# A change to a kernel

A Trainium2 kernel in Tile. Each change is traced through the code before it is run; then its result is given, and at the end why.

## The inputs

From the reference program:

~~~python
D_MODEL = 2048
BATCH = 1
SEQ = 256
DEPTH = 1
N_HEADS = 16
HEAD_DIM = D_MODEL // N_HEADS
N_KV_GROUPS = 4
GROUP_SIZE = N_HEADS // N_KV_GROUPS
Q_DIM = N_HEADS * HEAD_DIM
KV_DIM = N_KV_GROUPS * HEAD_DIM
CMP_LEN = 32
CMP_STRIDE = 16
SEL_BLOCK = 64
SEL_TOPN = 16
WINDOW = 512
Q_BLOCK = 64
SSM_CH = D_MODEL
SSM_GROUP = 16
SSM_NGROUPS = SSM_CH // SSM_GROUP
SSM_STATE = 64
DT_MIN = 1e-3
DT_MAX = 1e-1
D_FF = 4 * D_MODEL
EPS = 1e-6
NEG = -1e30
BIG = 1e6
PROJ_WIDTHS = [Q_DIM, KV_DIM, KV_DIM, KV_DIM, KV_DIM, KV_DIM, KV_DIM,
               3 * N_HEADS, SSM_CH, 2 * D_MODEL]
PROJ_COLS = sum(PROJ_WIDTHS)
PROJ_SPLITS = [int(v) for v in np.cumsum(PROJ_WIDTHS)[:-1]]
kernel_name = "hybrid_nsa_s5_gated_block"
~~~

The reference program's inputs, by name, type and shape:

~~~text
x: float32 [1, 256, 2048]
c: float32 [1, 2048]
w_ada: float32 [1, 2048, 12288]
b_ada: float32 [1, 12288]
g_mix: float32 [1, 2048]
w_in: float32 [1, 2048, 11312]
w_ck1: float32 [1, 32, 128, 128]
w_ck2: float32 [1, 128, 128]
pe_ck: float32 [1, 32, 128]
w_cv1: float32 [1, 32, 128, 128]
w_cv2: float32 [1, 128, 128]
pe_cv: float32 [1, 32, 128]
a_re: float32 [1, 128, 64]
a_im: float32 [1, 128, 64]
log_dt: float32 [1, 128]
b_re: float32 [1, 128, 64, 16]
b_im: float32 [1, 128, 64, 16]
c_re: float32 [1, 128, 16, 64]
c_im: float32 [1, 128, 16, 64]
d_skip: float32 [1, 2048]
w_glu: float32 [1, 2048, 2048]
b_glu: float32 [1, 2048]
w_out: float32 [1, 2048, 2048]
g_mlp: float32 [1, 2048]
w_up: float32 [1, 2048, 8192]
w_down: float32 [1, 8192, 2048]
g_final: float32 [2048]
~~~

## The kernel

This version passes the check below. Parts that the changes do not touch are left out, as marked.

~~~python
from contextlib import ExitStack
import numpy as np
import concourse.bass as bass
import concourse.tile as tile
from concourse import mybir
from concourse._compat import with_exitstack
FT = mybir.dt.float32
FR = mybir.dt.float32r
I32 = mybir.dt.int32
AF = mybir.ActivationFunctionType
OP = mybir.AluOpType
AX = mybir.AxisListType
D = 2048
SEQ = 256
NH = 16
HD = 128
EPS = 1e-6
MAGIC = 12582912.0
C_Q, C_KC, C_KS, C_VS, C_KW, C_VW, C_GT, C_SSM, C_GA, C_GB = (
    0, 2048, 3072, 3584, 4096, 4608, 5120, 5168, 7216, 9264)
A_SH1, A_SC1, A_GT1, A_SH2, A_SC2, A_GT2 = (i * D for i in range(6))
RAW, HI, LO = 4, 3, 3
SPLIT = 2
ADA2 = [0, 16, 16, 16, 32, 16]
ADA_PE = (0, 1, 3, 4, 5)
SCAN_END = 0.4
ATTN_WAIT = 5
AS0, AS1 = 2, 13
FIN_GAP = 2
LD0, LD1, P10, P11, P1N, IDLE = 8, 12, 12, 8, 69, 3
J_P1, J_P1C = 1, 0
J_PROJ, J_GLU, J_OUT, J_UP, J_DOWN = 1, 1, (1, 2), 1, (1, 2)
UP_WAIT = 6
U2_AHEAD = 2
ST = 3
CM0, CM1 = 3, 12
EM0, EM1, U0, U1, KI = 1, 7, 9, 11, 12
STK = 0
XL, XO = 1, 0
YL = 3
NORM = 1
TB0, TB1 = 4, 20
CY = (1, 2, 1)
LD2, PB, P1A = 52, 40, 38
CL0, CL1 = -30, -5
W_GB, W_GLU, W_OUT = (2, 16), (6, 10), (8, 0)
SQD = 2
YS = 6
VA, VB, VC = 2, 8, 10
KX = 20
IDLE2 = 2
KY = 0
CHUNKS = [(0, 2), (2, 4), (4, 8), (8, 12), (12, 16)]
LEAD, TAIL = 1, 3
PASS = (2, 3, 0, 1)
def constants():
    m = np.zeros((128, 464), np.float32)
    m[:, 0:128] = np.eye(128, dtype=np.float32)
    causal = np.where(np.arange(128)[None, :] <= np.arange(128)[:, None], 0.0, -1e30)
    end = np.arange(16) * 16 + 31
    ok0 = (end[None, :] <= np.arange(128)[:, None]) & (np.arange(16) < 15)[None, :]
    ok1 = (end[None, :] <= 128 + np.arange(128)[:, None]) & (np.arange(16) < 15)[None, :]
    m[:, 128:144] = np.where(ok0, 0.0, -1e30)
    m[:, 144:272] = causal
    m[:, 272:400] = causal
    m[:, 400:416] = np.where(ok1, 0.0, -1e30)
    m[:, 416:432] = ok0
    m[:, 432:448] = ok1
    m[0::32, 448] = 1.0
    m[:, 449] = 1.0
    return m
@with_exitstack
def block_kernel(ctx, tc, cst_in, x, c, w_ada, b_ada, g_mix, w_in, w_ck1, w_ck2, pe_ck,
                 w_cv1, w_cv2, pe_cv, a_re, a_im, log_dt, b_re, b_im, c_re, c_im, d_skip,
                 w_glu, b_glu, w_out, g_mlp, w_up, w_down, g_final, out):
    nc = tc.nc
    V, A, PE = nc.vector, nc.scalar, nc.tensor
    cp = ctx.enter_context(tc.tile_pool(name="const", bufs=1))
    rp = ctx.enter_context(tc.tile_pool(name="regions", bufs=1))
    wp = ctx.enter_context(tc.tile_pool(name="weights", bufs=1))
    sp = ctx.enter_context(tc.tile_pool(name="staging", bufs=1))
    pp_ = ctx.enter_context(tc.tile_pool(name="psum", bufs=1, space=bass.MemoryType.PSUM))
    dp = ctx.enter_context(tc.tile_pool(name="scratch", bufs=1, space=bass.MemoryType.DRAM))
    def bank(tag):
        return pp_.tile([128, 512], FT, tag=tag, name=tag)
    def pair_bank():
        return pp_.tile([128, 2, 512], FT, tag="T12", name="T12")
    def stage():
        return sp.tile([128, 512], FT, tag="st", name="st", bufs=ST)
    def big4():
        return sp.tile([128, 1024], FT, tag="s4", name="s4", bufs=2)
    def region(tag, n):
        return rp.tile([128, n], FT, tag=tag, name=tag)
    def scratch(name, shape):
        return dp.tile(shape, FT, tag=name, name=name)
    def fr(ap):
        return ap.bitcast(FR)
    def copy(out, in_, scale=1.0):
        A.activation(out=out, in_=in_, func=AF.Copy, scale=scale)
    def tt(out, a, b, op):
        V.tensor_tensor(out=out, in0=a, in1=b, op=op)
    def ts(out, a, s1, op1, s2=None, op2=None):
        if s2 is None:
            V.tensor_scalar(out=out, in0=a, scalar1=s1, scalar2=None, op0=op1)
        else:
            V.tensor_scalar(out=out, in0=a, scalar1=s1, scalar2=s2, op0=op1, op1=op2)
    def stt(out, a, s, b, op0, op1):
        V.scalar_tensor_tensor(out=out, in0=a, scalar=s, in1=b, op0=op0, op1=op1)
    def split(src, hi, lo):
        copy(hi, src)
        tt(lo, src, hi.bitcast(FT), OP.subtract)
    cst = cp.tile([128, 464], FT, name="cst")
    ident = cst[:, 0:128]
# ... lines 114 to 120 left out
    cols1 = cp.tile([128, 128], FT, name="cols1")
    cols2 = cp.tile([128, 64], FT, name="cols2")
    gmix_c, bada_c = cols1[:, 16:32], cols1[:, 32:128]
    gmlp_c, bglu_c, dskip_c, gfin_c = (cols2[:, 16 * i:16 * i + 16] for i in range(4))
    cond = cp.tile([128, 16], FT, name="cond")
    s1 = cp.tile([128, 16], FT, name="s1")
    sh1 = cp.tile([128, 16], FT, name="sh1")
    ada2 = cp.tile([128, 64], FT, name="ada2")
    gt1_c, sh2_c, sc2_c, gt2_c = (ada2[:, 16 * i:16 * i + 16] for i in range(4))
    s2 = cp.tile([128, 16], FT, name="s2")
    hb = cp.tile([128, 16], FT, name="hb")
    rbc = cp.tile([128, 256], FT, name="rbc")
    lam = cp.tile([128, 2, 64], FT, name="lam")
    l2r = cp.tile([128, 64], FT, name="l2r")
    l2i = cp.tile([128, 2, 64], FT, name="l2i")
    gates = cp.tile([128, 2, 48], FT, name="gates")
    small = cp.tile([128, 8], FT, name="small")
    ru = region("RU", 8192)
    uh = fr(ru[:, 0:4096]).rearrange("p (k t) -> p k t", k=16)
    ul = fr(ru[:, 4096:8192]).rearrange("p (k t) -> p k t", k=16)
    rx = region("RX", 16384)
    xT = rx[:, 0:4096].rearrange("p (k t) -> p k t", k=16)
    part = [rx[:, 4096 + 2048 * g:6144 + 2048 * g] for g in range(4)]
    tmp = rx[:, 12288:16384]
    rb = [region("RB0", 4096), region("RB1", 4096)]
    rs = region("RS", 4096)
    d_xT = scratch("d_xT", [128, 16, 256])
    d_kc = scratch("d_kc", [128, 64])
# ... lines 149 to 157 left out
    now = [0]
    def defer(n, fn):
        later.setdefault(now[0] + n, []).append(fn)
    def raw_tile():
        return wp.tile([128, 1024], FT, tag="raw", name="raw", bufs=RAW)
    def hi_tile():
        return wp.tile([128, 1024], FR, tag="hi", name="hi", bufs=HI)
    def lo_tile():
        return wp.tile([128, 1024], FR, tag="lo", name="lo", bufs=LO)
    class Unit:
        joint = lo_first = False
        def __init__(self, srcs, run, gemm=True, xprep=None, width=1024):
            self.srcs, self.do, self.gemm, self.xprep, self.width = srcs, run, gemm, xprep, width
        def load(self):
            self.raw = raw_tile()
            for view, src in self.srcs:
                nc.sync.dma_start(out=view(self.raw), in_=src)
        def prep(self):
            if self.gemm:
                w = self.width
                self.hi = hi_tile()[:, :w]
                copy(self.hi, self.raw[:, :w])
        def prep_lo(self):
            if self.gemm:
                w = self.width
                self.lo = lo_tile()[:, :w]
                tt(self.lo, self.raw[:, :w], self.hi.bitcast(FT), OP.subtract)
            if self.xprep:
                self.xs = self.xprep()
    def run_units(bgs):
# ... lines 188 to 193 left out
        def run_next():
            u = ready.pop(0)
            u.do(u)
        for i, u in enumerate(units):
# ... lines 198 to 204 left out
            if u.gemm:
                ready.append(u)
                while len(ready) > SPLIT or any(r.joint for r in ready[:-1]):
                    run_next()
            else:
# ... lines 210 to 216 left out
            for b in bgs:
                if b["start"] <= i:
                    if b.get("tick"):
                        span, at = b["end"] - b["start"] + 1, i - b["start"] + 1
                    else:
                        b.setdefault("from", count - 1)
                        span, at = max(1, gemms[min(b["end"], n - 1)] - b["from"]), count - b["from"]
                    want = min(b["total"], -(-b["total"] * at // span))
                    while b["done"] < want:
# ... lines 226 to 233 left out
        for i in sorted(later):
            for fn in later.pop(i):
                fn()
    def gemm_pass(src, col0, kts, ncol, k_first, k_last, xs, banks, finish, xprep=None, halves=None,
                  joint=1):
        per = 1024 // ncol
        nb = ncol // 256
        made, held = {}, []
        out_units = []
        def src_of(kt0):
            if halves is None:
                if per == 1:
                    return [(lambda r: r, src[kt0 * 128:(kt0 + 1) * 128, col0:col0 + ncol])]
                v = src[kt0 * 128:(kt0 + per) * 128, col0:col0 + ncol].rearrange("(k p) n -> p k n", p=128)
                return [(lambda r: r.rearrange("p (k n) -> p k n", k=per), v)]
            return [((lambda r, j=j: r[:, 512 * j:512 * j + 512]),
                     src[kt0 * 128:(kt0 + 1) * 128, h:h + 512]) for j, h in enumerate(halves)]
        def run(u, kt0):
            if kt0 == kts[0]:
                made["b"] = [bank(t) for t in banks]
            held.append((u, kt0))
            end = kt0 + per - 1 == kts[-1]
            if not end and len(kts) // per - kts.index(kt0) // per <= joint:
                return
            for j in range(ncol // 128):
                o = made["b"][j // 2][:, (j % 2) * 256:(j % 2) * 256 + 256]
                for w, k0 in held:
                    for t in range(per):
                        kt = k0 + t
                        xh, xl = w.xs if w.xprep else (xs[0][:, kt, :], xs[1][:, kt, :])
                        at = slice(t * ncol + j * 128, t * ncol + j * 128 + 128)
                        first, last = kt == kts[0], kt == kts[-1]
                        PE.matmul(out=o, lhsT=w.hi[:, at], rhs=xh, start=first and j % 2 == 0, stop=False,
                                  skip_group_check=True)
                        PE.matmul(out=o, lhsT=w.hi[:, at], rhs=xl, start=False, stop=False, skip_group_check=True)
                        PE.matmul(out=o, lhsT=w.lo[:, at], rhs=xh, start=False, stop=last, skip_group_check=True)
                if end and j % 2 == 1:
                    finish(j // 2, made["b"][j // 2])
            held.clear()
        for kt0 in kts[::per]:
            units_kt = Unit(src_of(kt0), lambda u, k=kt0: run(u, k),
                            xprep=(lambda k=kt0: xprep(k)) if xprep else None)
            units_kt.joint = joint > 1 and kt0 + per - 1 == kts[-1]
            out_units.append(units_kt)
        return out_units
    BA = ["A0", "A1", "A2", "A3"]
    chunks = CHUNKS
    def four_k(off, t0, n=256):
        return [(lambda r: r.rearrange("p (k n) -> p k n", k=4),
                 w_ada[0, t0 * 128:(t0 + 4) * 128, off:off + n].rearrange("(k p) n -> p k n", p=128))]
    def matvec4(ps, raw, t0):
        r = raw.rearrange("p (k n) -> p k n", k=4)
        for t in range(4):
            q = 32 * t
            PE.matmul(out=ps[q:q + 32, :], lhsT=cond[:, t0 + t:t0 + t + 1].to_broadcast([128, 32]),
                      rhs=r[:, t, :], start=t0 == 0, stop=t0 == 12, tile_position=(0, q), skip_group_check=True)
    def ada1_units(ci):
        k0, k1 = chunks[ci]
        w = (k1 - k0) * 128
        res = []
        for vi, off in enumerate((A_SC1, A_SH1)):
            hold = {}
            for c0 in range(0, w, 256):
                for t0 in range(0, 16, 4):
                    def run(u, t0=t0, c0=c0, vi=vi, hold=hold):
                        if t0 == 0 and c0 == 0:
                            hold["ps"] = bank("T0" if vi == 0 else "T3")
                        matvec4(hold["ps"][:, c0:c0 + 256], u.raw, t0)
                        if t0 == 12 and c0 + 256 == w:
                            st = stage()
                            copy(st[:, :w], hold["ps"][:, :w])
                            defer(1, lambda: ada1_cols(ci, vi, st))
                    res.append(Unit(four_k(off + k0 * 128 + c0, t0), run, gemm=False))
        return res
    def ada1_cols(ci, vi, st):
        k0, k1 = chunks[ci]
        n = k1 - k0
        ps = bank("T0" if vi == 0 else "T3")
        for j in range(n):
            PE.matmul(out=ps[:, j:j + 1], lhsT=st[:, j * 128:j * 128 + 128], rhs=sel, start=True, stop=True)
        if vi == 0:
            tt(s1[:, k0:k1], ps[:, :n], bada_c[:, 16 + k0:16 + k1], OP.add)
            stt(s1[:, k0:k1], s1[:, k0:k1], 1.0, gmix_c[:, k0:k1], OP.add, OP.mult)
        else:
            tt(sh1[:, k0:k1], ps[:, :n], bada_c[:, k0:k1], OP.add)
            for k in range(k0, k1, 2):
                defer(NORM * (k - k0) // 2, lambda k=k: norm_to(xT, s1, sh1, uh, ul, (k, k + 1)))
    def norm_to(src, s, sh, hi, lo, kts, row=rbc):
        t = {}
        for kt in kts:
            if (kt - kts[0]) % 2 == 0:
                st = stage()
                t[kt], t[kt + 1] = st[:, 0:256], st[:, 256:512]
            stt(t[kt], src[:, kt, :], s[:, kt:kt + 1], row, OP.mult, OP.mult)
            A.activation(out=hi[:, kt, :], in_=t[kt], func=AF.Identity, bias=sh[:, kt:kt + 1], scale=1.0)
        for kt in kts:
            stt(lo[:, kt, :], t[kt], sh[:, kt:kt + 1], hi[:, kt, :].bitcast(FT), OP.add, OP.subtract)
    un = {}
    def first_pass_units(ci):
        k0, k1 = chunks[ci]
        res = []
        for g in PASS:
            def finish(b, ps, g=g):
                acc = part[g][:, b * 512:(b + 1) * 512]
                if ci == 0:
                    copy(acc, ps)
                elif ci < len(chunks) - 1 or g < 3:
                    tt(acc, ps, acc, OP.add)
                else:
                    st = stage()
                    tt(st, ps, acc, OP.add)
                    A.dma_start(out=d_k[:, 2 * b:2 * b + 2, :], in_=st.rearrange("p (k t) -> p k t", k=2))
            kw = dict(halves=(C_KS, C_KW)) if g == 3 else {}
            col0 = (C_SSM, C_SSM + 1024, C_KC, 0)[g]
            res += gemm_pass(w_in[0], col0, list(range(k0, k1)), 1024, True, True, (uh, ul), BA, finish, joint=J_P1 if ci >= J_P1C else 1, **kw)
        return res
    def merge(a, b, lead=LEAD, tail=TAIL):
        res = a[:lead]
        a = a[lead:]
        ia = 0
        for ib, u in enumerate(b):
            res.append(u)
            want = min(len(a), (ib + 1) * len(a) // (len(b) - tail))
            res += a[ia:want]
            ia = want
        return res
    xt_done = {}
    def prelude():
        r1 = stage()[:, 0:128]
        nc.sync.dma_start(out=r1[0:16], in_=c.rearrange("o (k p) -> (o k) p", p=128))
        A.dma_start(out=r1[16:32], in_=g_mix.rearrange("o (k p) -> (o k) p", p=128))
        nc.sync.dma_start(out=r1[32:128], in_=b_ada.rearrange("o (k p) -> (o k) p", p=128))
        A.dma_start(out=cst, in_=cst_in)
        xs = rs.rearrange("p (t d) -> p t d", t=2)
        for t in range(2):
            nc.sync.dma_start(out=xs[:, t, :], in_=x[0, t * 128:(t + 1) * 128, :])
        r2 = stage()[:, 0:128]
        for i, a in enumerate((g_mlp, b_glu, d_skip)):
            nc.gpsimd.dma_start(out=r2[16 * i:16 * i + 16], in_=a.rearrange("o (k p) -> (o k) p", p=128))
        nc.gpsimd.dma_start(out=r2[48:64], in_=g_final.rearrange("(k p) -> k p", p=128))
        ps = bank("A0")
        PE.transpose(ps[:, 0:128], r1, ident)
        V.tensor_copy(out=cols1, in_=ps[:, 0:128])
        A.activation(out=cond, in_=cols1[:, 0:16], func=AF.Silu)
        return xs, r2
    def x_chain(xs, r2):
        tmp_sq = tmp[:, 0:2048]
        for t in range(2):
            for k in range(0, 16, 4):
                ps = bank(BA[(k // 4) % 4])
                for j in range(4):
                    PE.transpose(ps[:, j * 128:j * 128 + 128], xs[:, t, (k + j) * 128:(k + j + 1) * 128], ident)
                V.tensor_copy(out=xT[:, k:k + 4, t * 128:t * 128 + 128], in_=ps.rearrange("p (k t) -> p k t", k=4))
                if k == 4:
                    A.activation(out=tmp_sq, in_=xs[:, t, :], func=AF.Square, accum_out=small[:, t:t + 1])
                    yield
            yield
        ts(small[:, 0:2], small[:, 0:2], 1.0 / D, OP.mult, EPS, OP.add)
        rstd(small[:, 2:4], small[:, 0:2], small[:, 4:6])
        yield
        rms_row(bank("A0"))
        ps = bank("A1")
        PE.transpose(ps[:, 0:64], r2[0:64, :], ident[0:64, 0:64])
        V.tensor_copy(out=cols2, in_=ps[:, 0:64])
        ts(hb, bglu_c, 0.5, OP.mult)
        yield
    def keep_x():
        nc.gpsimd.dma_start(out=d_xT, in_=xT)
        yield
    def rstd(o, ssum, t):
        A.activation(out=t, in_=ssum, func=AF.Sqrt)
        V.reciprocal(out=o, in_=t)
        stt(t, o, -0.5, o, OP.mult, OP.mult)
        tt(t, t, ssum, OP.mult)
        stt(o, t, 1.5, o, OP.add, OP.mult)
    def v_exp(o, src, s):
        k, r, p, k1, k2 = s[:5]
        ts(r, src, -104.0, OP.max, 89.0, OP.min)
        ts(k, r, 1.44269504088896341, OP.mult, MAGIC, OP.add)
        ts(k, k, MAGIC, OP.subtract)
        stt(r, k, -0.693359375, r, OP.mult, OP.add)
        yield
        stt(r, k, 2.12194440e-4, r, OP.mult, OP.add)
        ts(p, r, 1.9875691500e-4, OP.mult, 1.3981999507e-3, OP.add)
        for cf in (8.3334519073e-3, 4.1665795894e-2, 1.6666665459e-1, 5.0000001201e-1):
# ... lines 419 to 441 left out
    def s5_loads():
        nc.sync.dma_start(out=ldt, in_=log_dt[0].rearrange("(q g) -> q g", g=2))
        nc.sync.dma_start(out=are, in_=a_re[0].rearrange("(q g) p -> q (g p)", g=2))
        nc.sync.dma_start(out=aim, in_=a_im[0].rearrange("(q g) p -> q (g p)", g=2))
        yield
    def s5_loads2():
        for i, a in enumerate((c_re, c_im)):
            nc.sync.dma_start(out=rcw[:, i], in_=a[0])
            yield
        for i, a in enumerate((b_re, b_im)):
            nc.sync.dma_start(out=rbw[:, i, :], in_=a[0].rearrange("(q g) p c -> q (g p c)", g=2))
            yield
    def s5_prep():
# ... lines 455 to 466 left out
        ts(n, n, MAGIC, OP.subtract)
        stt(r, n, -1.5703125, ait, OP.mult, OP.add)
        stt(r, n, -4.837512969970703125e-4, r, OP.mult, OP.add)
        yield
        stt(r, n, -7.54978995489188216e-8, r, OP.mult, OP.add)
        tt(r2, r, r, OP.mult)
        ts(s, r2, -1.9515295891e-4, OP.mult, 8.3321608736e-3, OP.add)
# ... lines 474 to 485 left out
        tt(co, co, r2, OP.mult)
        stt(co, r2, -0.5, co, OP.mult, OP.add)
        ts(co, co, 1.0, OP.add)
        yield
        ts(q, n, 0.25, OP.mult, -0.375, OP.add)
        ts(q, q, MAGIC, OP.add)
        ts(q, q, MAGIC, OP.subtract)
        stt(n, q, -4.0, n, OP.mult, OP.add)
        yield
        sg_s, sg_c, od, ev = (sc[:, 18 + i] for i in range(4))
# ... lines 496 to 546 left out
    def wait(n):
        for _ in range(n):
            yield
    def s5_operands():
# ... lines 551 to 556 left out
        def half():
            turn[0] += 1
            return pb[:, turn[0] % 2, :]
        ps = half()
# ... lines 561 to 563 left out
        coef = cp.tile([128, 2, 64], FT, tag="t1", name="coef")
# ... lines 565 to 599 left out
        def cmul(o, z, w):
            wr, wi = (w[:, i, :].unsqueeze(2).to_broadcast([128, 64, 16]) for i in range(2))
            for i, op in enumerate((OP.subtract, OP.add)):
                tt(o[i], z[i], wr, OP.mult)
                yield from wait(CY[0])
                tt(t4, z[1 - i], wi, OP.mult)
                yield from wait(CY[1])
                tt(o[i], o[i], t4, op)
                yield from wait(CY[2])
# ... lines 609 to 619 left out
        un["k0"] = cp.tile([128, 512], FT, tag="k0", name="k0")
# ... lines 621 to 671 left out
    def s5_keep():
        for i in range(4):
            nc.sync.dma_start(out=d_c[:, 2 + i // 2, 1024 * (i % 2):1024 * (i % 2) + 1024],
                                in_=tmp[:, 1024 * i:1024 * i + 1024])
            yield
    def s5_channels():
        un["r"] = region("RS", 4096)
        un["u"] = un["r"].rearrange("p (k a c) -> p k a c", k=16, a=2)
        for k in range(16):
            copy(un["u"][:, k], rx[:, 4096 + 256 * k:4352 + 256 * k].rearrange("p (c a) -> p a c", a=2))
            if k % 4 == 3:
                yield
# ... lines 684 to 686 left out
        def load(c4):
            stk = big4().rearrange("p (k w c) -> p k w c", k=4, w=2)
            for w in range(2):
                for h in range(2):
                    for a in range(2):
                        (nc.gpsimd if STK == 0 else nc.sync if STK == 1 else A).dma_start(out=stk[64 * h + 32 * a:64 * h + 32 * a + 32, :, w, :],
                                            in_=u[64 * w + 32 * h:64 * w + 32 * h + 32, 4 * c4:4 * c4 + 4, a, :])
            return stk
        un["stk"] = [load(0), load(1)]
        yield
        def go():
            yield from e_steps(un["stk"], load, u, bl)
        un["E"] = go()
    def e_steps(stks, load, u, bl):
        un["X"] = region("RX", 16384)
        X = un["X"].rearrange("p (c r q) -> p c r q", r=2, q=64)
# ... lines 703 to 725 left out
    def s5_scan():
        X = un["Xv"]
        t1 = cp.tile([128, 2, 64], FT, name="t1", tag="t1", bufs=1)
        t2 = cp.tile([128, 2, 64], FT, name="t2", tag="t2", bufs=1)
        lr = l2r.unsqueeze(1).to_broadcast([128, 2, 64])
        for k in range(1, 128):
            p = X[:, k - 1]
            tt(t1, p, lr, OP.mult)
            tt(t2, p[:, ::-1, :], l2i, OP.mult)
            tt(t1, t1, X[:, k], OP.add)
            tt(X[:, k], t1, t2, OP.add)
            yield
    def s5_matrices(i):
        r = region(f"RB{i}", 4096)
        un.setdefault("c", {})[i] = r.rearrange("p (r q n) -> p r q n", r=2, q=64)
        for n in range(0, 4096, 1024):
            nc.sync.dma_start(out=r[:, n:n + 1024],
                              in_=d_c[:, 2 * i + n // 2048, n % 2048:n % 2048 + 1024])
            yield
    def s5_outputs():
        cm = un["c"]
        X, u, k0 = un["Xv"], un["u"], un["k0"]
        turned = {}
        def turn(ct):
            t = sp.tile([128, 1024], FT, tag="xs", name="xs", bufs=2).rearrange("p (r q c) -> p r q c", r=2, q=4)
            for r_ in range(2):
                copy(t[:, r_], X[:, :, r_, 4 * ct:4 * ct + 4].rearrange("p c q -> p q c"))
            turned[ct] = t
        for ct in range(16):
# ... lines 755 to 783 left out
    def vs_units():
        made = {}
        def run(u, kt):
            if kt == 0:
                made["b"] = [bank(t) for t in BA]
            lo = u.lo
            for t in range(2):
                xh, xl = uh[:, kt, t * 128:t * 128 + 128], ul[:, kt, t * 128:t * 128 + 128]
                for s in range(2):
                    o = made["b"][2 * t + s]
                    at = slice(512 * s, 512 * s + 512)
                    PE.matmul(out=o, lhsT=xh, rhs=u.hi[:, at], start=kt == 0, stop=False)
                    PE.matmul(out=o, lhsT=xl, rhs=u.hi[:, at], start=False, stop=False)
                    PE.matmul(out=o, lhsT=xh, rhs=lo[:, at], start=False, stop=kt == 15)
                    if kt == 15:
                        st = stage()
                        copy(st, o)
                        A.dma_start(out=d_v[:, t, s, :], in_=st)
# ... lines 802 to 804 left out
    def gate_unit():
        def run(u):
            ps = bank("T0")
            h3 = u.hi.rearrange("p (k n) -> p k n", n=48)
            l3 = u.lo.rearrange("p (k n) -> p k n", n=48)
            for kt in range(16):
                o = ps[0:48, 0:256]
                PE.matmul(out=o, lhsT=h3[:, kt], rhs=uh[:, kt, :], start=kt == 0, stop=False)
                PE.matmul(out=o, lhsT=h3[:, kt], rhs=ul[:, kt, :], start=False, stop=False)
                PE.matmul(out=o, lhsT=l3[:, kt], rhs=uh[:, kt, :], start=False, stop=kt == 15)
            st = stage()
            A.activation(out=st[0:48, 0:256], in_=ps[0:48, 0:256], func=AF.Tanh, scale=0.5)
            def fin():
                p2 = bank("T0")
                for t in range(2):
                    PE.transpose(p2[:, 48 * t:48 * t + 48], st[0:48, t * 128:t * 128 + 128], ident[0:48, 0:48])
                ts(gates.rearrange("p i n -> p (i n)"), p2[:, 0:96], 0.5, OP.mult, 0.5, OP.add)
            defer(1, fin)
# ... lines 823 to 825 left out
    def wide_stage():
        if "r" not in spare:
            spare["r"] = region("RB1", 4096)
        spare["n"] += 1
        at = 512 * (spare["n"] % 8)
        return spare["r"][:, at:at + 512]
    def proj_units(col0, dst, kt0, func, scale, wide):
        res = []
        for g in range(2):
            def finish(b, ps, g=g):
                st = wide_stage() if wide else stage()
                A.activation(out=st, in_=ps, func=func, scale=scale)
                k = kt0 + g * 8 + 2 * b
                A.dma_start(out=dst[:, k:k + 2, :], in_=st.rearrange("p (k t) -> p k t", k=2))
            res += gemm_pass(w_in[0], col0 + 1024 * g, list(range(16)), 1024, True, True, (uh, ul), BA, finish, joint=J_PROJ)
        return res
    def ada2_units(vec, half, tag):
        off = (A_GT1, A_SH2, A_SC2, A_GT2)[vec] + 1024 * half
        hold = {}
        def run(u, kt):
            if kt == 0:
                hold["a"] = big4()
                ts(hold["a"], u.raw, cond[:, 0:1], OP.mult)
            else:
                stt(hold["a"], u.raw, cond[:, kt:kt + 1], hold["a"], OP.mult, OP.add)
            if kt == 15:
                defer(FIN_GAP, fin1)
        def fin1():
            ps = bank(tag)
            for i in range(2):
                PE.matmul(out=ps[32 * i:32 * i + 32, :], lhsT=ones32, rhs=hold["a"][:, 512 * i:512 * i + 512],
                          start=True, stop=True, tile_position=(0, 32 * i))
            hold["s"] = stage()
            copy(hold["s"][0:64], ps[0:64, :])
            defer(FIN_GAP, fin2)
        def fin2():
            ps = bank(tag)
            for j in range(4):
                PE.transpose(ps[:, 64 * j:64 * j + 64], hold["s"][0:64, 128 * j:128 * j + 128], ident[0:64, 0:64])
            k0 = 16 * vec + 8 * half
            bk = 32 + 16 * vec + 8 * half
            tt(ada2[:, k0:k0 + 8].rearrange("p (h j) -> p h j", h=2),
               ps[:, 0:256].rearrange("p (j h n) -> p h j n", j=4, h=2)[:, :, :, 0],
               bada_c[:, bk:bk + 8].rearrange("p (h j) -> p h j", h=2), OP.add)
            if vec == 2 and half == 1:
                stt(s2, sc2_c, 1.0, gmlp_c, OP.add, OP.mult)
        return [Unit([(lambda r: r, w_ada[0, kt * 128:(kt + 1) * 128, off:off + 1024])],
                     lambda u, k=kt: run(u, k), gemm=False) for kt in range(16)]
    def ada2_pe_units(vec, quarter):
        off = (A_GT1, A_SH2, A_SC2, A_GT2)[vec] + 512 * quarter
        hold = {}
        def run(u, j, half):
            hold[half] = u.raw
            if half == 0:
                return
            if j == 0:
                hold["s"] = big4()[:, 0:512]
            ps = bank("T3")
            for kt in range(16):
                r = hold[kt // 8].rearrange("p (k n) -> p k n", k=8)
                q = 32 * (kt % 4)
                PE.matmul(out=ps[q:q + 32, 0:128], lhsT=cond[:, kt:kt + 1].to_broadcast([128, 32]),
                          rhs=r[:, kt % 8, :], start=kt < 4, stop=kt >= 12, tile_position=(0, q))
            copy(hold["s"][:, 128 * j:128 * j + 128], ps[:, 0:128])
            if j == 3:
                defer(1, fin)
        def fin():
            ps = bank("T3")
            for j in range(4):
                PE.transpose(ps[:, 128 * j:128 * j + 128], hold["s"][:, 128 * j:128 * j + 128], ident)
            k0 = 16 * vec + 4 * quarter
            V.tensor_reduce(out=ada2[:, k0:k0 + 4], in_=ps.rearrange("p (j g n) -> p j g n", j=4, g=4)[:, :, :, 0],
                            axis=AX.X, op=OP.add)
            tt(ada2[:, k0:k0 + 4], ada2[:, k0:k0 + 4], bada_c[:, 32 + k0:36 + k0], OP.add)
            if vec == 2 and quarter == 3:
                stt(s2, sc2_c, 1.0, gmlp_c, OP.add, OP.mult)
# ... lines 902 to 905 left out
    at = {}
    def attn_setup():
# ... lines 908 to 917 left out
        vc = cp.tile([128, 512], FT, tag="k0", name="vc")
# ... lines 919 to 932 left out
    def load_tb():
        for g in range(4):
            hs_ = slice(4 * g, 4 * g + 4)
            nc.sync.dma_start(out=at["tB"][:, hs_, :], in_=d_g[:, 16 + 4 * g:20 + 4 * g, :])
            yield
# ... lines 938 to 947 left out
        ps = bank("T0")
# ... lines 949 to 964 left out
    def compress_units():
        hold = {}
        res = []
        for l0 in range(0, 32, 8):
            for s, w in enumerate((w_ck1, w_cv1)):
                def run(u, l0=l0, s=s):
                    hold[s] = u
                    if s == 0:
                        return
                    if l0 == 0:
                        hold["ps"] = bank("T0")
                    ps = hold["ps"]
                    for l in range(l0, l0 + 8):
                        for i in range(2):
                            wl = hold[i].raw.rearrange("p (l e) -> p l e", l=8)[:, l - l0, :]
                            v, o = l // 16, l % 16
                            xs_ = cz["t"][:, i, v, o].rearrange("p g n -> p (g n)")
                            PE.matmul(out=ps[64 * i:64 * i + 60, 0:128], lhsT=xs_, rhs=wl, start=l == 0, stop=l == 31,
                                      tile_position=(0, 64 * i), skip_group_check=True)
                    if l0 == 24:
                        fin1()
                res.append(Unit([(lambda r: r.rearrange("p (l e) -> p l e", l=8),
                                  w[0, l0:l0 + 8].rearrange("l d e -> d l e"))], run, gemm=False))
        def fin1():
            hid = czr[:, 512:640]
            V.memset(hid, 0.0)
            for i in range(2):
                A.activation(out=hid[64 * i:64 * i + 60, :], in_=hold["ps"][64 * i:64 * i + 60, 0:128],
                             func=AF.Gelu_apprx_tanh)
            hv = czr[:, 768:896].rearrange("p (g n) -> p g n", g=4)
            V.memset(czr[:, 640:960], 0.0)
            defer(1, lambda: fin2(hid, hv))
        def fin2(hid, hv):
            ht = czr[:, 640:768]
            kc = czr[:, 896:960].rearrange("p (g n) -> p g n", g=4)
            ps = bank("T0")
            PE.transpose(ps[:, 0:128], hid, ident)
            V.tensor_copy(out=ht[:, 0:60], in_=ps[:, 0:60])
            V.tensor_copy(out=hv[:, :, 0:15], in_=ps[:, 64:124].rearrange("p (g n) -> p g n", g=4))
            defer(1, lambda: fin3(ht, hv, kc))
        def fin3(ht, hv, kc):
            ps = bank("T0")
            PE.matmul(out=ps[:, 0:60], lhsT=cz["w2"][:, 0:128], rhs=ht[:, 0:60], start=True, stop=True)
            V.tensor_copy(out=kc[:, :, 0:15], in_=ps[:, 0:60].rearrange("p (g n) -> p g n", g=4))
            nc.gpsimd.dma_start(out=d_kc, in_=czr[:, 896:960])
            ps = bank("T3")
            for g in range(4):
                PE.matmul(out=ps[0:32, 128 * g:128 * g + 128], lhsT=hv[:, g, :], rhs=cz["w2"][:, 128:256],
                          start=g == 0, stop=True, skip_group_check=True)
            vc = czr[0:32, 960:1472]
            copy(vc, ps[0:32, :])
            A.dma_start(out=d_vc, in_=vc)
        return res
    def attention():
        fa = at["free"]
        P = [fa[:, 832 * i:832 * i + 832] for i in range(2)]
        PT = [fa[:, 1664:2688]] * 2
# ... lines 1022 to 1025 left out
        S = {}
        def scores(h):
            g = h // 4
            S0, S1 = bank("T0"), pair_bank()
            PE.matmul(out=S0[:, 0:272], lhsT=q[:, h, 0:128], rhs=K[:, g, 0:272], start=True, stop=True)
            PE.matmul(out=S1[:, 0, 0:272], lhsT=q[:, h, 128:256], rhs=K[:, g, 0:272], start=True, stop=True)
            PE.matmul(out=S1[:, 1, 16:272], lhsT=q[:, h, 128:256], rhs=K[:, g, 272:528], start=True, stop=True)
            S["s"] = S0, S1
        def exps(h):
# ... lines 1035 to 1038 left out
            tt(S0[:, 0:272], S0[:, 0:272], m0, OP.add)
            V.tensor_reduce(out=mx[:, 0:1], in_=S0[:, 0:16], axis=AX.X, op=OP.max)
            V.tensor_reduce(out=mx[:, 1:3], in_=S0[:, 16:272].rearrange("p (s n) -> p s n", s=2), axis=AX.X, op=OP.max)
            tt(S1[:, 0, 0:16], S1[:, 0, 0:16], m1c, OP.add)
            ts(nm[:, 0:3], mx[:, 0:3], -1.0, OP.mult)
            tt(S1[:, 1, 16:272], S1[:, 1, 16:272], m0[:, 16:272], OP.add)
            V.tensor_reduce(out=mx[:, 3:4], in_=S1[:, 0, 0:16], axis=AX.X, op=OP.max)
            V.tensor_reduce(out=mx[:, 4:6], in_=S1[:, :, 16:272].rearrange("p b (s n) -> p s b n", s=2), axis=AX.XY, op=OP.max)
            ts(nm[:, 3:6], mx[:, 3:6], -1.0, OP.mult)
            A.activation(out=pc[:, 0, 0:16], in_=S0[:, 0:16], func=AF.Exp, bias=nm[:, 0:1])
            for s in range(2):
                A.activation(out=p[:, 128 * s:128 * s + 128], in_=S0[:, 16 + 128 * s:144 + 128 * s], func=AF.Exp,
                             bias=nm[:, 1 + s:2 + s], accum_out=su[:, 1 + s:2 + s])
            A.activation(out=pc[:, 1, 0:16], in_=S1[:, 0, 0:16], func=AF.Exp, bias=nm[:, 3:4])
            for s in range(2):
                A.activation(out=p[:, 256 + 256 * s:512 + 256 * s].rearrange("p (b n) -> p b n", b=2),
                             in_=S1[:, :, 16 + 128 * s:144 + 128 * s], func=AF.Exp,
                             bias=nm[:, 4 + s:5 + s], accum_out=su[:, 4 + s:5 + s])
        def weigh(h):
# ... lines 1058 to 1061 left out
            V.tensor_reduce(out=su.rearrange("p (i b) -> p i b", i=2)[:, :, 0], in_=pc[:, :, 0:16], axis=AX.X, op=OP.add)
            ts(su, su, 1e-30, OP.max)
            V.reciprocal(out=cf, in_=su)
            tt(cf.rearrange("p (i b) -> p i b", i=2), cf.rearrange("p (i b) -> p i b", i=2),
# ... lines 1066 to 1068 left out
            for s in range(2):
                A.activation(out=p[:, 128 * s:128 * s + 128], in_=p[:, 128 * s:128 * s + 128], func=AF.Copy,
                             scale=cf[:, 1 + s:2 + s])
                ts(p[:, 256 + 256 * s:512 + 256 * s], p[:, 256 + 256 * s:512 + 256 * s], cf[:, 4 + s:5 + s], OP.mult)
        def turn1(h):
            p, o = P[h % 2], PT[h % 2]
            ps = bank("T3")
            for s in range(2):
                PE.transpose(ps[:, 256 * s:256 * s + 128], p[:, 128 * s:128 * s + 128], ident)
                PE.transpose(ps[:, 256 * s + 128:256 * s + 256], p[:, 256 + 256 * s:384 + 256 * s], ident)
            copy(o[:, 0:512], ps)
        def turn2(h):
            p, o = P[h % 2], PT[h % 2]
            ps = bank("A2")
            for s in range(2):
                PE.transpose(ps[:, 128 * s:128 * s + 128], p[:, 384 + 256 * s:512 + 256 * s], ident)
            for i in range(2):
                PE.transpose(ps[0:32, 256 + 128 * i:384 + 128 * i], p[:, 768 + 32 * i:800 + 32 * i], ident)
            copy(o[:, 512:768], ps[:, 0:256])
            copy(o[0:32, 768:1024], ps[0:32, 256:512])
        def values(h):
            g = h // 4
            o = PT[h % 2]
            ps = bank("A3")
            hd = slice(128 * g, 128 * g + 128)
            PE.matmul(out=ps[:, 0:256], lhsT=vv[:, 0, 0, hd], rhs=o[:, 0:256], start=True, stop=False, skip_group_check=True)
            PE.matmul(out=ps[:, 0:256], lhsT=vv[:, 0, 1, hd], rhs=o[:, 256:512], start=False, stop=False, skip_group_check=True)
            PE.matmul(out=ps[:, 0:256], lhsT=at["vc"][0:32, g, :], rhs=o[0:32, 768:1024], start=False, stop=False, skip_group_check=True)
            PE.matmul(out=ps[:, 128:256], lhsT=vv[:, 1, 0, hd], rhs=o[:, 512:640], start=False, stop=False, skip_group_check=True)
            PE.matmul(out=ps[:, 128:256], lhsT=vv[:, 1, 1, hd], rhs=o[:, 640:768], start=False, stop=True, skip_group_check=True)
            stt(m[:, h, :], at["tA"][:, h, :], 1.0, ps[:, 0:256], OP.add, OP.mult)
        for h in range(NH + 1):
            if h < NH:
# ... lines 1102 to 1113 left out
    def glu_units():
        res = []
        ry = {}
        def xs_of(kt0):
            if "h" not in ry:
                ry["h"], ry["l"] = uh, ul
                ry["n"] = 0
            while ry["n"] < min(16, kt0 + 2):
                k = ry["n"]
                split(un["ys"][:, k, :], ry["h"][:, k, :], ry["l"][:, k, :])
                ry["n"] += 1
        un["split"] = xs_of
        class View:
            def __init__(self, key):
                self.key = key
            def __getitem__(self, i):
                xs_of(i[1] + YL)
                return ry[self.key][i]
        for g in range(4):
            def finish(b, ps, g=g):
                st = stage()
                ct = g * 4 + 2 * b
                for j in range(2):
                    A.activation(out=st[:, 256 * j:256 * j + 256], in_=ps[:, 256 * j:256 * j + 256], func=AF.Tanh,
                                 scale=0.5, bias=hb[:, ct + j:ct + j + 1])
                ys = un["ys"][:, ct:ct + 2, :].rearrange("p k t -> p (k t)")
                tb = at["tB"][:, ct:ct + 2, :].rearrange("p k t -> p (k t)")
                stt(st, st, 1.0, ys, OP.add, OP.mult)
                stt(tb, tb, 1.0, st, OP.add, OP.mult)
            us = gemm_pass(w_glu[0], 512 * g, list(range(16)), 512, True, True, (View("h"), View("l")), BA[:2], finish,
                           joint=J_GLU)
            res += us
        return res
    hs = {}
    def out_units():
        def slot(i):
            if "s" not in hs:
                hs["s"] = region("RB0", 4096)
            f = hs["s"]
            return fr(f[:, 512 * i:512 * i + 256]), fr(f[:, 512 * i + 256:512 * i + 512])
        res = []
        for g in range(2):
            made = {}
            def xprep(kt, g=g, made=made):
                for k in range(kt, min(16, kt + 1 + XO)):
                    if k not in made:
                        made[k] = hi, lo = slot(k % 8)
                        m2 = at["m"][:, k, :]
                        if g == 0:
                            stt(m2, at["tB"][:, k, :], 0.5, m2, OP.mult, OP.add)
                        copy(hi, m2, scale=0.5)
                        stt(lo, m2, 0.5, hi.bitcast(FT), OP.mult, OP.subtract)
                return made[kt]
            def finish(b, ps, g=g):
                if "h" not in hs:
                    hs["r"] = region("RS", 4096)
                    hs["h"] = hs["r"].rearrange("p (k t) -> p k t", k=16)
                acc = at["free"][:, 0:512]
                ct = g * 8 + 2 * b
                for j in range(2):
                    stt(hs["h"][:, ct + j, :], ps[:, 256 * j:256 * j + 256], gt1_c[:, ct + j:ct + j + 1],
                        at["q"][:, ct + j, :], OP.mult, OP.add)
                hv = hs["h"][:, ct:ct + 2, :].rearrange("p k t -> p (k t)")
                if g == 0:
                    defer(1, lambda: sumsq(hv, acc, ct == 0))
                else:
                    squares(b, hv, acc, at["free"][:, 512 + 512 * b:1024 + 512 * b])
                    if b == 3:
                        row = rms_row(sums["ps"][:, 1])
                        u2_start(row)
            res += gemm_pass(w_out[0], 1024 * g, list(range(16)), 1024, True, True, None, BA, finish, xprep=xprep,
                             joint=J_OUT[g])
        def first(old=res[0].prep):
            nc.gpsimd.dma_start(out=at["q"], in_=d_xT)
            old()
            defer(4, sqrt_table)
        res[0].prep = first
        return res
    def sqrt_table():
        A.activation(out=small[:, 6:7], in_=one, func=AF.Sqrt)
    sums = {}
    def sumsq(h, acc, first):
        if first:
            A.activation(out=acc, in_=h, func=AF.Square)
        else:
            st = stage()
            A.activation(out=st, in_=h, func=AF.Square)
            defer(1, lambda: tt(acc, acc, st, OP.add))
    def squares(b, h, acc, sq, turn=None):
        A.activation(out=sq, in_=h, func=AF.Square)
        if b == 0:
            sums["ps"], sums["sq"] = pair_bank(), []
        ps = sums["ps"][:, 0]
        def add(t, first=False, last=False):
            for j in range(2):
                for k in range(2):
                    PE.matmul(out=ps[:, k:k + 1], lhsT=t[:, 256 * j + 128 * k:256 * j + 128 * k + 128], rhs=one,
                              start=first and j == 0 and k == 0, stop=last and j == 1, skip_group_check=True)
        if b and b <= SQD:
            tt(acc, acc, sums["sq"][b - 1], OP.add)
        if turn:
            turn()
        if b == 3:
            add(acc, first=True)
            for t in sums["sq"][SQD:]:
                add(t)
            add(sq, last=True)
            sv = small[:, 0:2]
            ts(sv, ps[:, 0:2], 1.0 / D, OP.mult, EPS, OP.add)
            rstd(small[:, 2:4], sv, small[:, 4:6])
        sums["sq"].append(sq)
    def rms_row(ps):
        for t in range(2):
            PE.matmul(out=ps[:, t * 128:t * 128 + 128], lhsT=small[:, 2 + t:3 + t].to_broadcast([128, 128]),
                      rhs=ident, start=t == 0, stop=True, skip_group_check=True)
        copy(rbc, ps[:, 0:256])
        return ps[:, 0:256]
    u2 = {}
    def u2_start(row):
        r = region("RU", 8192)
        u2["h"] = fr(r[:, 0:4096]).rearrange("p (k t) -> p k t", k=16)
        u2["l"] = fr(r[:, 4096:8192]).rearrange("p (k t) -> p k t", k=16)
        for kt in range(0, 16, 2):
            if kt < 2:
                u2_tile(kt, row)
            else:
                defer(kt - U2_AHEAD, lambda kt=kt: u2_tile(kt, rbc))
    def u2_tile(kt, row):
        norm_to(hs["h"], s2, sh2_c, u2["h"], u2["l"], (kt, kt + 1), row)
    h1 = {}
    class U2View:
        def __init__(self, key):
            self.key = key
        def __getitem__(self, i):
            return u2[self.key][i]
    def up_units():
        res = []
        for g in range(8):
            def finish(b, ps, g=g):
                if "h" not in h1:
                    h1["h"] = region("RX", 16384).rearrange("p (k t) -> p k t", k=64)
                ct = g * 8 + 2 * b
                o = h1["h"][:, ct:ct + 2, :].rearrange("p k t -> p (k t)")
                A.activation(out=o, in_=ps, func=AF.Relu)
                defer(1, lambda: A.activation(out=o, in_=o, func=AF.Square))
            res += gemm_pass(w_up[0], 1024 * g, list(range(16)), 1024, True, True, (U2View("h"), U2View("l")), BA, finish, joint=J_UP)
        return res
    fin = {}
    def down_units():
        def slot(i):
            if "r" not in fin:
                fin["r"] = region("RB0", 4096)
            f = fin["r"]
            return fr(f[:, 512 * i:512 * i + 256]), fr(f[:, 512 * i + 256:512 * i + 512])
        res = []
        for g in range(2):
            made = {}
            def xprep(kt, made=made):
                for k in range(kt, min(64, kt + 1 + XL)):
                    if k not in made:
                        made[k] = slot(k % 8)
                        split(h1["h"][:, k, :], *made[k])
                return made[kt]
            def finish(b, ps, g=g):
                if "o" not in fin:
                    fin["u"] = region("RU", 8192)
                    fin["o"] = fin["u"][:, 0:4096].rearrange("p (t n) -> p t n", t=2)
                    fin["acc"] = fin["u"][:, 4096:4608]
                    fin["sq"] = fin["u"][:, 4608:6656]
                    fin["t"] = region("RB1", 4096)
                ct = g * 8 + 2 * b
                h = hs["h"][:, ct:ct + 2, :]
                for j in range(2):
                    stt(h[:, j, :], ps[:, 256 * j:256 * j + 256], gt2_c[:, ct + j:ct + j + 1], h[:, j, :],
                        OP.mult, OP.add)
                hv = h.rearrange("p k t -> p (k t)")
                acc = fin["acc"]
                t = fin["t"][:, 512 * b:512 * b + 512]
                for j in range(2):
                    if g == 0 or j == 0:
                        A.activation(out=t[:, 256 * j:256 * j + 256], in_=h[:, j, :], func=AF.Copy,
                                     scale=gfin_c[:, ct + j:ct + j + 1])
                    else:
                        ts(t[:, 256 * j:256 * j + 256], h[:, j, :], gfin_c[:, ct + j:ct + j + 1], OP.mult)
                def turn():
                    pb = bank(("T0", "T3")[b % 2])
                    for tok in range(2):
                        for j in range(2):
                            PE.transpose(pb[:, tok * 256 + j * 128:tok * 256 + j * 128 + 128],
                                         t[:, 256 * j + 128 * tok:256 * j + 128 * tok + 128], ident)
                    o = fin["o"][:, :, ct * 128:ct * 128 + 256]
                    copy(o, pb.rearrange("p (t n) -> p t n", t=2))
                if g == 0:
                    defer(1, lambda: sumsq(hv, acc, ct == 0))
                    defer(1 + b, turn)
                else:
                    squares(b, hv, acc, fin["sq"][:, 512 * b:512 * b + 512], fin.pop("turn", None))
                    fin["turn"] = turn
                    if b == 3:
                        turn()
                        last()
            res += gemm_pass(w_down[0], 1024 * g, list(range(64)), 1024, True, True, None, BA, finish, xprep=xprep,
                             joint=J_DOWN[g])
        return res
    def last():
        o = fin["o"]
        for q in range(4):
            for t in range(2):
                v = o[:, t, 512 * q:512 * q + 512]
                if t == 0:
                    ts(v, v, small[:, 2 + t:3 + t], OP.mult)
                else:
                    A.activation(out=v, in_=v, func=AF.Copy, scale=small[:, 2 + t:3 + t])
                (nc.sync if t == 0 else nc.scalar).dma_start(
                    out=out[0, t * 128:t * 128 + 128, 512 * q:512 * q + 512], in_=v)
    def weave(main, extra, tail=6, head=0):
        if not extra:
            return list(main)
        res, ie = [], 0
        for i, u in enumerate(main):
            res.append(u)
            want = max(0, min(len(extra), (i + 1 - head) * len(extra) // (len(main) - tail - head)))
            res += extra[ie:want]
            ie = want
        return res
    with tc.manual_schedule():
# ... lines 1340 to 1354 left out
        def some(a=[next(dist)]):
            lo_, a[0] = a[0], next(dist)
            return e2[lo_:a[0]]
# ... lines 1358 to 1362 left out
        marks["gb"] = len(units)
        units += weave(proj_units(C_GB, d_g, 16, AF.Tanh, 0.5, False), some(), *W_GB)
        marks["glu"] = len(units)
        units += weave(glu_units(), some(), *W_GLU)
# ... lines 1367 to 1375 left out
        def at_(name, f, nxt):
            return int(marks[name] + f * (marks[nxt] - marks[name]))
# ... lines 1378 to 1399 left out
_INS = ["x", "c", "w_ada", "b_ada", "g_mix", "w_in", "w_ck1", "w_ck2", "pe_ck", "w_cv1", "w_cv2", "pe_cv",
        "a_re", "a_im", "log_dt", "b_re", "b_im", "c_re", "c_im", "d_skip", "w_glu", "b_glu", "w_out",
        "g_mlp", "w_up", "w_down", "g_final"]
def kernel(**inputs):
    import concourse.bacc as _bacc
    import concourse.tile as _tile
    from concourse import mybir as _mybir
    from concourse.bass_utils import run_bass_kernel_spmd as _run
    nc = _bacc.Bacc("TRN2", target_bir_lowering=False, num_devices=1, dynamic_dma_scratch_size=8192)
    arrays = {"in_cst_dram": constants()}
    for name in _INS:
        arrays[f"in_{name}_dram"] = np.ascontiguousarray(inputs[name])
    args = [nc.dram_tensor(n, a.shape, _mybir.dt.from_np(a.dtype), kind="ExternalInput").ap()
            for n, a in arrays.items()]
    o = nc.dram_tensor("out_0_dram", (1, SEQ, D), FT, kind="ExternalOutput").ap()
# ... lines 1415 to 1419 left out
~~~

## The check

Each version is built for the chip and then run in the instruction-level simulator with its race detector on. The run must end, and the outputs must be finite and agree with the reference within bounds. A version can fail by a data race, a semaphore race, a deadlock, NaN or inf, wrong values, a read of memory that it has not written, or a refusal by the build. The simulator fills memory that was never written with NaN and refuses most reads of bytes that still belong to an earlier tile. Tile gives a tile its slot at its first write; tiles of one tag take their slots in the order in which the code first writes them, while other ready work may be reordered; a deadlock over slots is found when the kernel is built.

## Change 1, to the kernel above

~~~diff
--- before.py
+++ after.py
@@ -276,6 +276,25 @@
             units_kt.joint = joint > 1 and kt0 + per - 1 == kts[-1]
             out_units.append(units_kt)
         return out_units
+    def wide_pass(src, col0, pairs, finish):
+        made, res = {}, []
+        def run(u, k0):
+            if k0 == 0:
+                made["b"] = [bank(t) for t in BA]
+            for j in range(4):
+                o = made["b"][j]
+                for t in range(2):
+                    xp = pairs(k0 + t)
+                    at = slice(512 * t + 128 * j, 512 * t + 128 * j + 128)
+                    PE.matmul(out=o, lhsT=u.hi[:, at], rhs=xp, start=k0 + t == 0, stop=False, skip_group_check=True)
+                    PE.matmul(out=o[:, 0:256], lhsT=u.lo[:, at], rhs=xp[:, 0], start=False, stop=k0 + t == 15,
+                              skip_group_check=True)
+                if k0 == 14:
+                    finish(j, o)
+        for k0 in range(0, 16, 2):
+            v = src[k0 * 128:(k0 + 2) * 128, col0:col0 + 512].rearrange("(k p) n -> p k n", p=128)
+            res.append(Unit([(lambda r: r.rearrange("p (k n) -> p k n", k=2), v)], lambda u, k=k0: run(u, k)))
+        return res
     BA = ["A0", "A1", "A2", "A3"]
     chunks = CHUNKS
     def four_k(off, t0, n=256):
@@ -1230,7 +1249,7 @@
         return ps[:, 0:256]
     u2 = {}
     def u2_start(row):
-        r = region("RU", 8192)
+        u2["r"] = r = region("RU", 8192)
         u2["h"] = fr(r[:, 0:4096]).rearrange("p (k t) -> p k t", k=16)
         u2["l"] = fr(r[:, 4096:8192]).rearrange("p (k t) -> p k t", k=16)
         for kt in range(0, 16, 2):
@@ -1241,22 +1260,25 @@
     def u2_tile(kt, row):
         norm_to(hs["h"], s2, sh2_c, u2["h"], u2["l"], (kt, kt + 1), row)
     h1 = {}
-    class U2View:
-        def __init__(self, key):
-            self.key = key
-        def __getitem__(self, i):
-            return u2[self.key][i]
     def up_units():
         res = []
-        for g in range(8):
+        def pairs(kt):
+            return fr(u2["r"]).rearrange("p (s k t) -> p k s t", s=2, k=16)[:, kt]
+        for g in range(16):
             def finish(b, ps, g=g):
                 if "h" not in h1:
                     h1["h"] = region("RX", 16384).rearrange("p (k t) -> p k t", k=64)
-                ct = g * 8 + 2 * b
-                o = h1["h"][:, ct:ct + 2, :].rearrange("p k t -> p (k t)")
-                A.activation(out=o, in_=ps, func=AF.Relu)
-                defer(1, lambda: A.activation(out=o, in_=o, func=AF.Square))
-            res += gemm_pass(w_up[0], 1024 * g, list(range(16)), 1024, True, True, (U2View("h"), U2View("l")), BA, finish, joint=J_UP)
+                if b % 2 == 0:
+                    h1["st"] = stage()
+                st = h1["st"][:, 256 * (b % 2):256 * (b % 2) + 256]
+                copy(st, ps[:, 256:512])
+                tt(st, ps[:, 0:256], st, OP.add)
+                if b % 2:
+                    st = h1["st"]
+                    ct = g * 4 + b - 1
+                    o = h1["h"][:, ct:ct + 2, :].rearrange("p k t -> p (k t)")
+                    defer(1, lambda: stt(o, st, 0.0, st, OP.max, OP.mult))
+            res += wide_pass(w_up[0], 512 * g, pairs, finish)
         return res
     fin = {}
     def down_units():
~~~

### Trace

1. Hunks in order.
- Hunk 1 adds `wide_pass`. It takes banks A0..A3, eight units per group, two k-tiles per unit, weights viewed as k=2 by n=512, and issues two matmuls per k-tile per bank, 512 and 256 columns wide.
- Hunk 2 stores the RU tile in `u2["r"]`.
- Hunk 3 drops `U2View`, adds `pairs`, and uses 16 groups of 512 columns. It also replaces the Relu/Square pair by a copy, an add and a deferred `stt`, with tag "st" as staging.
- Unchanged are `u2_start`'s `defer(kt - U2_AHEAD, ...)`, `SPLIT`, `UP_WAIT` and `norm_to`.

2. Weight indexing. A unit loads rows k0*128..(k0+2)*128 as [128, 2, 512], which is 1024 columns of `raw`. For t=1, j=3 the slice is 512+384=896..1024, inside the tile. For k0=14 the rows end at 2048. For g=15, col0=7680 and the columns end at 8192 = D_FF. The unit count is 16*8=128, against 8*16=128 before, so marks counted in units do not move.

3. Moving operand. RU has 8192 columns, "p (s k t) -> p k s t" with s=2, k=16, t=256. `[:, kt]` gives [128, 2, 256] with step 4096 between s=0 and s=1. s=0 is columns 256*kt of the hi half and s=1 is 4096+256*kt, the lo half. These are the bytes that `norm_to` writes through `u2["h"]` and `u2["l"]`, both as float32r. The partition comes from dim 0 and the later steps stay inside the row. There are 512 moving elements, which is the permitted maximum. The output is one full bank in two dimensions against an rhs in three, with equal element counts. Whether the builder wants equal ranks is not printed, and nothing shown refuses it.

4. PSUM accumulation. Does `start` on 512 columns hurt the second matmul? The k0=0, t=0 matmul clears and writes the whole bank, setting the bits on all 512 columns. Next, `lo * xh` with start=False adds onto columns 0:256. At t=1 both halves add. Each j owns its own bank, so no second group clears it. The last write to columns 256:512 has stop=False, but the Trainium skill's PSUM page states that `last_mm` has no observable effect. Columns 0:256 hold hi*xh + lo*xh and columns 256:512 hold hi*xl. Their sum is the old result.

5. Finish. For b=0, `copy(st, ps[:, 256:512])` is ScalarE from PSUM to SBUF. Then `tt(st, ps[:, 0:256], st, OP.add)` has one PSUM input and one SBUF input, which is legal. For b=1 the second half of the same stage is filled, and `st` is rebound to the 512-wide tile. Each `finish` call has its own locals, so the lambda keeps its own `o` and `st`. `ct = g*4 + b - 1` gives 0 and 2 for g=0, and 60 and 62 for g=15. max(v,0)*v is relu squared. The values are right.

6. Staging slots. ST=3. A group's end takes two stages and frees them one index later. A `u2_tile` at that index takes the third and is registered earlier in `later`. No request for a fourth is seen before the `stt`s are traced, so no cycle appears here.

7. Who writes k-tile kt of RU before it is read? Now a unit consumes two k-tiles, while `u2_start` still uses `defer(kt - U2_AHEAD, ...)`. Let L be the index of the last unit of out. It is joint, so `any(r.joint for r in ready[:-1])` runs it when the next gemm unit is appended. Without filler units that is index L+1. There `finish` with b=3 calls `u2_start`:
- kt=0 at once and kt=2 with defer(0);
- kt=4 at L+3, kt=6 at L+5, kt=8 at L+7;
- kt=10 at L+9, kt=12 at L+11, kt=14 at L+13.

8. Old readers. Without filler units, up unit m is appended at L+1+m, and with SPLIT=2 it runs at L+3+m. Formerly it read kt=m. Tile kt (even) is traced at L-1+kt, so without filler units the reader came four indices after it. For m=14 the read is then at L+17 and the write at L+13.

9. New readers. Unit m reads kt=2m and 2m+1 at L+3+m.
- m=0: kt 0,1 read at L+3, written at L+1.
- m=2: kt 4,5 read at L+5, written at L+3.
- m=3: kt 6,7 read at L+6, written at L+5.
- m=4: kt 8,9 read at L+7, written at L+7; the order depends on omitted lines in `run_units`.
- m=5: kt 10,11 read at L+8, written at L+9.
- m=7: kt 14,15 read at L+10, written at L+13.

From m=5 the matmul is traced before the `norm_to` that fills its columns.

10. Does anything printed push the readers later? `pairs(k0 + t)` slices the tile and calls nothing. Unlike `View.__getitem__` in glu with `xs_of`, it does not produce the tile on demand. `UP_WAIT = 6` is defined, but its use is in omitted lines. Were it six filler units after out, unit 7 would run at L+16 and the writes would be in time. `run_units` is partly left out, and so is the assembly of `units` after glu. The printed code gives no such delay.

11. Consequence. Tile derives dependencies from trace order, so a read traced before its write gets no edge from it; the later write waits for the read. `region("RU", 8192)` in `u2_start` is a new tile over the slot that held `uh` and `ul`. Its columns 2560.. and 6656.. are not yet written under this tile when m=5 reads them. The bytes belong to the earlier tile, and the simulator refuses that read before values can be compared.

12. Remaining place: down. Its first xprep reads k=0 and 1 of `h1["h"]`, written by group 0 long before. k=60..63 come from group 15, and down reads them about 60 units later. Closed.

13. Weighing. The arithmetic, PSUM bits, layout and staging close. The doubled consumption rate against an unchanged production rate does not close on the printed lines, and it is met in the first up group. The main doubt is the hidden use of `UP_WAIT`, with a small further doubt about operand ranks. The forecast is a read of RU columns not yet written under the new tile.

Verdict before the run: it reads memory that it has not written, or goes out of bounds (chance of passing: 40 in 100).

### Result

The version read memory that it had not written, or went out of bounds.

~~~text
RuntimeError: Attempt to read data for sbuf tensor RU_12100 (id: 1042) accessed memory that's potentially conflicting with
  - RU_87 (line 93, id: 21)
~~~

## Trying a fix

Step 11 found it: RU_12100 is the tile of `u2_start`, RU_87 the earlier one that line 93, in `region`, made for `uh` and `ul`. Units now eat two k-tiles per index; `u2_tile` must supply two per index. Halving the deferral keeps `wide_pass` and the gradual filling.

~~~diff
--- before.py
+++ after.py
@@ -1257,5 +1257,5 @@
                 u2_tile(kt, row)
             else:
-                defer(kt - U2_AHEAD, lambda kt=kt: u2_tile(kt, rbc))
+                defer((kt - U2_AHEAD) // 2, lambda kt=kt: u2_tile(kt, rbc))
     def u2_tile(kt, row):
         norm_to(hs["h"], s2, sh2_c, u2["h"], u2["l"], (kt, kt + 1), row)
~~~

On the indices of steps 7 to 9, tile kt is now written at L + kt/2 and read at L + 3 + kt/2, so every pair has three indices in hand; kt=14 is written at L+7, before the first group ends at L+10. Each `norm_to` finishes with its stage before another starts, so three slots should serve. The remaining risks are left-out scheduling lines and a second fault hidden behind the refused read. Chance of passing: 84 in 100.

The patched version passed the check.

The run confirms that the halved deferral puts the writes before their readers in the simulator, not on a chip; the exact indices stay unconfirmed. The patch cures the fault and keeps `wide_pass`. It gives up spacing: one `u2_tile` per index instead of one every two. "every pair has three indices in hand" is false for kt=0: written at L+1 and read at L+3, it has two. No other printed place needs the mend.

## Why change 1 failed

The rule comes from the code and the message. A reader traced before its writer gets no edge to it, and the simulator refuses most reads of bytes that still belong to an earlier tile.

What protected these lines before was only the margin: one k-tile was read per index, so an even kt from 2 on was read at least four indices after its write.

A chip would be harmed too. By the code, the matmul would multiply old contents of RU into the up projection (not run).

The trace in hindsight. Steps 7 to 9 decided it, by setting the write indices against the read indices. But the formula of step 8, L-1+kt for every even kt, does not hold for kt=0, which step 7 rightly puts at L+1.

Step 10 rested on left-out lines: how `UP_WAIT` and the unit list after glu are used. Its six filler units would help only if the left-out branch for units without a gemm runs the last unit of out early; otherwise `u2_start` would move later together with the readers. The result settles that no hidden delay saved the readers, although the exact indices, and with them unit 5 as the first bad reader, remain unconfirmed. The doubt in step 3 about a two-dimensional output against a three-dimensional rhs is also settled for the builder, since the patched version keeps those operands and passed.

To carry over. When a change moves the reads of a pass or its deferred writes in the trace, as by consuming more tiles per unit, recount the trace index of every deferred producer against its reader, including a middle and the last tile, because the first few can still be in time.
